# A change to a kernel

A Trainium2 kernel in raw Bass. Each change is traced through the code before it is run; then its result is given, and at the end why.

## The inputs

From the reference program:

~~~python
D_MODEL = 1024
BATCH = 1
SEQ = 256
DEPTH = 4
HEAD_DIM = 64
N_HEADS = D_MODEL // HEAD_DIM
D_FF = 2816
NORM_EPS = 1e-6
N_MIXERS = 3
REL_BUCKETS = 32
REL_MAX_DIST = 1024
QBLK = 128
A_KV_HEADS = 2
A_WINDOW = 128
B_KV_GROUPS = 4
CMP_LEN = 32
CMP_STRIDE = 16
CMP_HIDDEN = 256
SLC_BLK = 64
SLC_TOPK = 16
B_WINDOW = 512
B_QCHUNK = 128
MOBA_BLK = 256
MOBA_TOPK = 3
MOBA_QCHUNK = 64
NEG = -1e30
TINY = 1e-30
A_IN = N_HEADS * HEAD_DIM + 2 * A_KV_HEADS * HEAD_DIM
B_IN = N_HEADS * HEAD_DIM + 6 * B_KV_GROUPS * HEAD_DIM + 3 * N_HEADS
C_IN = 3 * N_HEADS * HEAD_DIM
N_A_LAYERS = (DEPTH + 2) // 3
N_B_LAYERS = (DEPTH + 1) // 3
N_C_LAYERS = DEPTH // 3
DEPTH_2 = 1
GRID_W = 64
N_Q_HEADS = 8
N_KV_HEADS = 2
GQA_GROUP = N_Q_HEADS // N_KV_HEADS
ATTN_W = N_Q_HEADS * HEAD_DIM
KV_W = N_KV_HEADS * HEAD_DIM
Q_BLOCK = 128
ROPE_THETA = 10000.0
SSD_HEAD_DIM = 64
SSD_HEADS = 8
SSD_W = SSD_HEADS * SSD_HEAD_DIM
SSD_GROUPS = 2
HEADS_PER_GROUP = SSD_HEADS // SSD_GROUPS
def setup_inputs(seed=0):
    out = dict(first_inputs(seed))
    for name, value in second_inputs(seed + 1).items():
        if name != "x":
            out[name + "_2"] = value
    return out
def setup_inputs(seed=0):
    import zlib
    import numpy as np
    out = dict(_drawn_inputs(seed))
    spreads = {}
    factors = {'norm_mix_w_2': 8.0,
     'b_gate_2': 8.0,
     'q_norm_w_2': 8.0,
     'k_norm_w_2': 8.0,
     'conv_b_2': 8.0,
     'dt_bias_2': 3.019,
     'd_skip_2': 81.421,
     'ssd_norm_w_2': 8.0,
     'norm_ffn_w_2': 7.272,
     'b_router_group_2': 8.0,
     'b_router_expert_2': 33.271}
    for name, (base, spread) in spreads.items():
        noise = np.random.default_rng([zlib.crc32(name.encode()), seed]).standard_normal(out[name].shape)
        drawn = base * np.exp(spread * noise) if base else spread * noise
        out[name] = __import__('jax').numpy.asarray(drawn.astype(out[name].dtype))
    for name, factor in factors.items():
        out[name] = (out[name] * factor).astype(out[name].dtype)
    return out
~~~

## The kernel

This version passes the check below. Parts that the changes do not touch are left out, as marked.

~~~python
from contextlib import ExitStack
import numpy as np
import concourse.bass as bass
from concourse import mybir
F32 = mybir.dt.float32
F32R = mybir.dt.float32r
I32 = mybir.dt.int32
ALU = mybir.AluOpType
ACT = mybir.ActivationFunctionType
AX = mybir.AxisListType.X
P = 128
SEQ = 256
NT = SEQ // P
D = 1024
KT = D // P
# ... lines 16 to 22 left out
EPS = 1e-6
# ... lines 24 to 26 left out
RING = 3
SLOT = 3 * KT * PAIR
# ... lines 29 to 53 left out
SLOTS = 5 * P
# ... lines 55 to 100 left out
def block_list(which=None):
    blocks = []
    for i in range(4):
        blocks.append(dict(kind="ffn", layer=i, sub=0))
        blocks.append(dict(kind="ABCA"[i], layer=i, j=i // 3))
        blocks.append(dict(kind="ffn", layer=i, sub=1))
    blocks.append(dict(kind="H"))
    blocks.append(dict(kind="moe"))
    return blocks if which is None else [blocks[i] for i in which]
def expert_units():
    slots, units = [], []
    big = iter(range(2 * 4))
    def slot(pos, j):
# ... lines 114 to 116 left out
        for T in tiles:
            units.append(dict(u=len(units), n=n, T=T, e=j // 2, first=j == 0, last=j == 7,
# ... lines 119 to 126 left out
        self.kind = kind
# ... lines 128 to 134 left out
class Semaphores:
    def __init__(self, nc, ctx):
        def some(names):
            return [ctx.enter_context(nc.semaphore(n)) for n in names.split()]
        self.raw0, self.raw1, self.raw2, self.slots_used = \
            some("raw0 raw1 raw2 slots_used")
        self.gain1, self.x_in, self.consts_in = \
            some("gain1 x_in consts_in")
        self.bias_rows_in, self.bias_tab, self.bias_ps, self.bias_sum, self.bias_rows_out, self.bias_in = \
            some("bias_rows_in bias_tab bias_ps bias_sum bias_rows_out bias_in")
# ... lines 145 to 152 stand in the diff
            some("x_tr hk_hi hk_lo r2_ps r2_bc")
        self.gu_hi, self.dn_hi, self.gu_lo, self.dn_lo, self.gu_done, self.silu = \
            some("gu_hi dn_hi gu_lo dn_lo gu_done silu")
        self.gate_cross, self.up_cross, self.gate_sum, self.up_sum = some("gate_cross up_cross gate_sum up_sum")
        self.gate_scaled, self.up_scaled, self.hid_done, self.hid_hi, self.hid_lo, self.down_done = \
            some("gate_scaled up_scaled hid_done hid_hi hid_lo down_done")
        self.proj, self.evac_act, self.evac_dve = \
            some("proj evac_act evac_dve")
        self.scores, self.sbias, self.smax, self.sexp, self.coef, self.psc = \
            some("scores sbias smax sexp coef psc")
        self.pT, self.pT_sb, self.oPV, self.oT_sb = \
            some("pT pT_sb oPV oT_sb")
        self.cmp_small, self.z2, self.gelu, self.chidT_ps = \
            some("cmp_small z2 gelu chidT_ps")
        self.chidT, self.kcb_ps, self.kcb, self.s_cmp, self.cmp_arg, self.cmp_exp = \
            some("chidT kcb_ps kcb s_cmp cmp_arg cmp_exp")
        self.pc, = some("pc")
        self.h_rows, self.h_small, self.h_sq, self.h_rope, self.h_qk_ps, self.h_qT = \
            some("h_rows h_small h_sq h_rope h_qk_ps h_qT")
        self.h_kT, self.h_ao, self.h_conv, self.h_silu, self.h_dtarg = \
            some("h_kT h_ao h_conv h_silu h_dtarg")
        self.h_dtexp, self.h_dta, self.h_acol_ps, self.h_cb_ps, self.h_xt_ps, self.h_row = \
            some("h_dtexp h_dta h_acol_ps h_cb_ps h_xt_ps h_row")
        self.h_acol, self.h_cb, self.h_xtok, self.h_rinv, self.h_ssdT = \
            some("h_acol h_cb h_xtok h_rinv h_ssdT")
        self.h_arg, self.h_exp, self.h_y, self.h_yss, self.h_yn, self.h_yT_ps = \
            some("h_arg h_exp h_y h_yss h_yn h_yT_ps")
        self.h_yT, self.h_so, self.h_merge2, self.h_mT_ps, self.h_mT_act, self.h_mT_dve, self.h_zs = \
            some("h_yT h_so h_merge2 h_mT_ps h_mT_act h_mT_dve h_zs")
        self.h_w_sum, self.h_bias_row = some("h_w_sum h_bias_row")
        self.e_small, self.e_lg, self.e_arg, self.e_exp, self.e_comb = \
            some("e_small e_lg e_arg e_exp e_comb")
        self.e_turn_act, self.e_turn_dve, self.e_x_hi, self.e_x_lo = \
            some("e_turn_act e_turn_dve e_x_hi e_x_lo")
        self.e_group, self.e_count, self.e_order, self.e_place, self.e_gather = \
            some("e_group e_count e_order e_place e_gather")
        self.e_h_hi, self.e_h_lo, self.e_weights_ps, self.e_weights, self.e_rows, self.e_back = \
            some("e_h_hi e_h_lo e_weights_ps e_weights e_rows e_back")
        self.e_gu_half, self.e_hid_tr, self.e_y_hi, self.e_y_lo = \
            some("e_gu_half e_hid_tr e_y_hi e_y_lo")
        self.chain_act, self.chain_dve, self.out_done = \
            some("chain_act chain_dve out_done")
class Program:
    def __init__(self, nc, ins, out, blocks, ctx):
        self.nc, self.ins, self.out, self.blocks = nc, ins, out, blocks
# ... lines 198 to 202 left out
    def number_fills(self):
        fill = 0
        for b in self.blocks:
            b["fill0"] = fill
            fill += {"ffn": NPAIR, "moe": NEXP * DEXP // PAIR, "A": 5, "B": 9, "C": 8, "H": 12}[b["kind"]]
    def map_memory(self):
# ... lines 209 to 222 left out
        self.xs = new("x_scaled", [P, NT, D])
# ... lines 224 to 230 left out
        self.gain = [new(f"gain{i}", [P, D]) for i in range(2)]
# ... lines 232 to 235 left out
        self.hT_hi, self.hT_lo = self.hT_both[:, :, 0, :], self.hT_both[:, :, 1, :]
        self.gu_hi = new("gu_hi", [P, 2, 2 * KT, P], F32R)
        self.gu_lo = new("gu_lo", [P, 2, 2 * KT, P], F32R)
        self.dn_hi = new("down_hi", [P, 2, D], F32R)
        self.dn_lo = new("down_lo", [P, 2, D], F32R)
        self.sg = new("silu_gate", [P, 2, SEQ])
        self.hid = new("hidden", [P, 2, SEQ])
# ... lines 243 to 326 left out
        spare = self.raw_at + 4 * SLOT * ((moe["fill0"] + 2) % RING if moe else 0)
# ... lines 328 to 358 left out
        self.st = new("stats", [P, 64])
# ... lines 360 to 367 left out
        self.psum = self.ctx.enter_context(nc.psum_tensor("psum_all", [P, 8, 512], F32))
        self.ident = self.cst[:, C_ID:C_ID + P]
# ... lines 370 to 376 left out
        self.sem = Semaphores(self.nc, self.ctx)
# ... lines 378 to 380 left out
        ins = self.ins
# ... lines 382 to 446 left out
    def mixer_layout(self, b):
        ins, kind = self.ins, b["kind"]
        loads, items = [], []
        def cols(w, *ranges):
# ... lines 451 to 503 left out
        elif kind == "C":
            w = ins["c_w_in"][0]
            vs, qs, ks = [], [], []
            vs.append(cols(w, (2 * D, 512)))
            for c in range(2):
                qs.append(cols(w, (512 * c, 512)))
                ks.append(cols(w, (D + 512 * c, 512)))
            vs.append(cols(w, (2 * D + 512, 512)))
# ... lines 512 to 524 left out
        else:
            w = ins["w_in_2"][0]
            c0 = H_QK + 128 + SSD_W
            f = cols(w, (c0, 4 * P))
            for t in range(4):
                T(f, t * P, None)
            f = cols(w, (c0 + 4 * P, 2 * P + 2 * SSD_H))
# ... lines 532 to 534 left out
            f = cols(w, (H_QK, 128 + SSD_W))
            N(f, 128, SSD_W, [self.z[:, a, :] for a in range(NT)], silu=True)
            N(f, 0, 128, [self.v[:, a, 0:128] for a in range(NT)])
            f = cols(w, (0, H_QK))
# ... lines 539 to 541 left out
            for g in range(4):
                f = cols(w, (c0 + 512 * g, 512))
# ... lines 544 to 555 left out
        sem = self.sem.chain_dve if name == "dve" else self.sem.chain_act
        ins.then_inc(sem, 1)
        engine.wait_ge(sem, self.chain[name])
    def plink(self, pool, ins):
        self.chain["pool"] += 1
        ins.then_inc(self.sem.mean_sq, 1)
        pool.wait_ge(self.sem.mean_sq, self.chain["pool"])
# ... lines 563 to 565 left out
def stream_weights(K, sp):
    ins = K.ins
    def wait_free(n):
        if n >= RING:
# ... lines 570 to 574 left out
            elif how == "y":
                sp.wait_ge(K.sem.y_done, 4 * (k + 1))
# ... lines 577 to 592 left out
    for b in K.blocks:
        n0 = b["fill0"]
        if b["kind"] == "ffn":
# ... lines 596 to 650 left out
def mixer_parts(K, load, slot):
    cuts = [(0, 3), (3, 6), (6, 8)]
    if load[0] == "cols":
# ... lines 654 to 661 left out
    view = slot[:, 0:nr * width].rearrange("p (r f) -> p r f", r=nr)
    src = w.rearrange("(r p) f -> p r f", p=P)
    third = [(0, nr // 3), (nr // 3, 2 * nr // 3), (2 * nr // 3, nr)]
    return [(view[:, a:b, :], src[:, r0 + a:r0 + b, :]) for a, b in third]
def store_x(K, sp):
# ... lines 667 to 673 stand in the diff
    return b is not None and b["kind"] == "ffn"
def x_order(b):
# ... lines 676 to 687 stand in the diff
    nc = K.nc
    n = ss.shape[1]
    v, y, t = (K.nt[:, i, 0:n] for i in range(3))
    def link(i):
        K.link(dve, "dve", i)
    link(nc.vector.tensor_scalar(v, ss, inv_n, EPS, ALU.mult, ALU.add))
# ... lines 694 to 702 left out
PRE_SS, PRE_V, PRE_R, POST_SS, POST_V, POST_R = 16, 20, 24, 32, 36, 40
def pool_pre(K, pool, b):
    nc, n, st = K.nc, b["n"], K.st
    v = st[:, PRE_V:PRE_V + NT]
    pool.wait_ge(K.sem.x_sq, 4 * (n + 1))
    K.plink(pool, nc.gpsimd.tensor_tensor(v, st[:, PRE_SS:PRE_SS + NT], st[:, PRE_SS + NT:PRE_SS + 2 * NT], ALU.add))
    K.plink(pool, nc.gpsimd.tensor_scalar(v, v, 1.0 / D, EPS, ALU.mult, ALU.add))
    nc.gpsimd.tensor_tensor(st[:, PRE_R:PRE_R + NT], v, K.minus_half.to_broadcast([P, NT]), ALU.pow)\
        .then_inc(K.sem.r_pre, NT)
def pool_post(K, pool, b):
    if not has_post(b):
        return
# ... lines 715 to 724 stand in the diff
def y_half(K, h, a):
    return K.psum[:, 2 * a + h, :]
def half(h):
    return slice(h * 512, (h + 1) * 512)
def act_x_square(K, act, b, h, a):
    wait_x(K, act, b, h, a)
    K.nc.scalar.activation(K.xs[:, a, half(h)], K.x[:, a, half(h)], ACT.Square,
                           accum_out=K.st[:, PRE_SS + NT * h + a:PRE_SS + NT * h + a + 1]).then_inc(K.sem.x_sq, 1)
# ... lines 733 to 764 stand in the diff
    K.nc.vector.scalar_tensor_tensor(out=K.hT_lo[:, k, :], in0=turned_k(K, k), scalar=g,
                                     in1=K.hT_hi[:, k, :].bitcast(F32), op0=ALU.mult, op1=ALU.subtract)\
        .then_inc(K.sem.hk_lo, 1)
def dve_into_folded(K, dve, prev, b):
    if prev is None:
        for k in range(4):
            dve_low_h(K, dve, b, k)
        dve_lo_gu(K, dve, 0, b["fill0"] % RING, b["tile0"] + 1)
        for k in range(4, KT):
# ... lines 774 to 790 stand in the diff
    f, T0, F0 = b["t"], b["tile0"], b["fill0"]
    def high(k):
        g = K.gcol[:, f * KT + k:f * KT + k + 1]
        act.wait_ge(K.sem.x_tr, KT * f + k + 1)
        K.nc.scalar.activation(K.hT_hi[:, k, :] if folds(b) else K.hT[:, k, :], turned_k(K, k), ACT.Copy, scale=g)\
            .then_inc(K.sem.hk_hi, 1)
    if prev is None:
        act.wait_ge(K.sem.gcol, 1)
        for k in range(4):
            high(k)
        for h, a in x_order(b):
            act_x_square(K, act, b, h, a)
        act_split_gu(K, act, 0, F0 % RING, 16 * (F0 + 1))
        for k in range(4, KT):
            high(k)
        act_split_gu(K, act, 1, F0 % RING, 16 * (F0 + 1))
        act_split_dn(K, act, 0, F0 % RING, 16 * (F0 + 1), None)
# ... lines 808 to 825 stand in the diff
        K.nc.tensor.matmul(K.psum[:, 7, SEQ:2 * SEQ], K.ident, K.cst[:, 0:SEQ], start=True, stop=True)
# ... lines 827 to 840 stand in the diff
        ins = K.nc.tensor.matmul(K.psum[:, 4, a * P:(a + 1) * P],
                                 K.st[:, PRE_R + a:PRE_R + a + 1].to_broadcast([P, P]), K.ident,
                                 start=True, stop=True)
    ins.then_inc(K.sem.r2_ps, 1)
def pool_gains(K, pool, b):
    n = b["n"]
# ... lines 847 to 853 stand in the diff
def raw_gu(K, slot, t):
    r = K.raw[:, slot, :] if isinstance(slot, int) else K.raw[:, bass.ds(slot, 1), :].rearrange("p a s -> p (a s)")
    return r[:, 0:2 * KT * PAIR].rearrange("p (k f) -> p k f", f=PAIR)[:, :, t * P:(t + 1) * P]
def raw_dn(K, slot, t):
    r = K.raw[:, slot, :] if isinstance(slot, int) else K.raw[:, bass.ds(slot, 1), :].rearrange("p a s -> p (a s)")
    o = 2 * KT * PAIR + t * D
    return r[:, o:o + D]
def act_split_gu(K, act, t, slot, landed):
    act.wait_ge(K.sem_raw[0], landed)
    act.wait_ge(K.sem_raw[1], landed)
    K.nc.scalar.activation(K.gu_hi[:, t, :, :], raw_gu(K, slot, t), ACT.Copy).then_inc(K.sem.gu_hi, 1)
# ... lines 865 to 869 left out
def dve_lo_gu(K, dve, t, slot, done):
    dve.wait_ge(K.sem.gu_hi, done)
    K.nc.vector.tensor_tensor(K.gu_lo[:, t, :, :], raw_gu(K, slot, t), K.gu_hi[:, t, :, :].bitcast(F32),
                              ALU.subtract).then_inc(K.sem.gu_lo, 1)
# ... lines 874 to 877 left out
def act_ffn(K, act, b):
    nc, T0, F0, n = K.nc, b["tile0"], b["fill0"], b["n"]
# ... lines 880 to 883 left out
    def silu(t, done, free, first=False):
        gate, up = (0, 2) if first else (4 + 2 * t, 5 + 2 * t)
# ... lines 886 to 891 left out
        nc.scalar.activation(K.sg[:, t, :], K.sg[:, t, :], ACT.Silu).then_inc(K.sem.silu, 1)
    s0, s1 = F0 % RING, (F0 + 1) % RING
    silu(0, T0 + 1, T0 if T0 else None, first=True)
# ... lines 895 to 914 left out
    after = K.blocks[n + 1] if n + 1 < len(K.blocks) else None
# ... lines 916 to 918 left out
    if folds(after):
# ... lines 920 to 923 left out
    if folds(after):
        split_gu(1, F1 % RING, 16 * (F1 + 1))
def dve_ffn(K, dve, b):
    nc, T0, F0 = K.nc, b["tile0"], b["fill0"]
# ... lines 928 to 931 left out
    def times_up(t, done, first=False):
        gate, up = (K.psum[:, 0, 0:SEQ], K.psum[:, 2, 0:SEQ]) if first else \
            (K.psum[:, 4 + 2 * t, 0:SEQ], K.psum[:, 5 + 2 * t, 0:SEQ])
        dve.wait_ge(K.sem.gate_cross, done)
        nc.vector.tensor_tensor(K.sg[:, t, :], gate, K.cross[:, 0, :], ALU.add).then_inc(K.sem.gate_sum, 1)
        dve.wait_ge(K.sem.gate_sum, done)
        nc.vector.tensor_tensor(K.sg[:, t, :], K.sg[:, t, :], K.r2_bc[:, :], ALU.mult).then_inc(K.sem.gate_scaled, 1)
# ... lines 939 to 944 left out
        nc.vector.tensor_tensor(K.hid[:, t, :], K.sg[:, t, :], K.us[:, t, :], ALU.mult).then_inc(K.sem.hid_done, 1)
    def lo_hid(t, done):
        dve.wait_ge(K.sem.hid_hi, done)
        nc.vector.tensor_tensor(K.hid_lo[:, t, :], K.hid[:, t, :], K.hid_hi[:, t, :].bitcast(F32),
# ... lines 949 to 951 left out
    times_up(0, T0 + 1, first=True)
# ... lines 953 to 969 left out
    after = K.blocks[b["n"] + 1] if b["n"] + 1 < len(K.blocks) else None
# ... lines 971 to 974 left out
    if folds(after):
# ... lines 976 to 978 left out
    if folds(after):
        lo_gu(1, F1 % RING, T1 + 2)
def pool_ffn(K, pool, b):
    nc, T0 = K.nc, b["tile0"]
    def high(t, done, dn_free):
        pool.wait_ge(K.sem.hid_done, done)
        if dn_free is not None:
            pool.wait_ge(K.sem.down_done, dn_free)
        nc.gpsimd.tensor_tensor(K.hid_hi[:, t, :], K.hid[:, t, :], K.one.to_broadcast([P, SEQ]), ALU.mult)\
            .then_inc(K.sem.hid_hi, 1)
    high(0, T0 + 1, None)
    high(1, T0 + 2, None)
    with pool.Fori(1, b["pairs"]) as i:
        t0, tm, t1, t2 = (pool.snap(i * 2 + (T0 + k)) for k in (0, -1, 1, 2))
        high(0, t1, tm)
        high(1, t2, t0)
def pe_ffn(K, pe, b):
    nc, T0, f = K.nc, b["tile0"], b["f"]
    def products(out, t, j, k):
        w_hi, w_lo = K.gu_hi[:, t, j, :], K.gu_lo[:, t, j, :]
        nc.tensor.matmul(out, w_hi, K.hT_both[:, k, :, :].rearrange("p c s -> p (c s)"), start=k == 0, stop=False)
        return nc.tensor.matmul(out[:, 0:SEQ], w_lo, K.hT_hi[:, k, :], start=False, stop=k == KT - 1)
    def first_tile():
# ... lines 1002 to 1012 stand in the diff
                ins = products(K.psum[:, 2 * part, :], 0, part * KT + k, k)
        ins.then_inc(K.sem.gu_done, 1)
    def gate_up(t, lo_done, bank_free, rstd=False):
        pe.wait_ge(K.sem.gu_lo, lo_done)
        if bank_free is not None:
            pe.wait_ge(K.sem.up_sum, bank_free)
# ... lines 1019 to 1025 stand in the diff
    def down(t, lo_done, first=False, last=False):
        pe.wait_ge(K.sem.dn_lo, lo_done)
        pe.wait_ge(K.sem.hid_lo, lo_done)
        for a in range(NT):
            h_hi, h_lo = (h[:, t, a * P:(a + 1) * P] for h in (K.hid_hi, K.hid_lo))
            for half in range(2):
                out = K.psum[:, 2 * a + half, :]
                d_hi, d_lo = (d[:, t, half * 512:(half + 1) * 512] for d in (K.dn_hi, K.dn_lo))
                nc.tensor.matmul(out, h_hi, d_hi, start=first, stop=False)
                nc.tensor.matmul(out, h_hi, d_lo, start=False, stop=False)
                ins = nc.tensor.matmul(out, h_lo, d_hi, start=False, stop=last)
                if last:
                    ins.then_inc(K.sem.y_done, 1)
# ... lines 1039 to 1041 left out
    gate_up(1, T0 + 2, None, rstd=True)
    down(0, T0 + 1, first=True)
# ... lines 1044 to 1052 left out
    pe.wait_ge(K.sem.y_done, 4 * (b["n"] + 1))
    pe.nop().then_inc(K.sem.down_done, 1)
def wait_evac(K, eng, b, q):
    it = b["items"][q]
    eng.wait_ge(K.sem.evac_act if it["by"] == "act" else K.sem.evac_dve, it["ev"])
def units_of(b):
# ... lines 1059 to 1063 left out
    for u, (a, quad, s) in enumerate(order):
        scored = s < 2
        units.append(dict(a=a, quad=quad, s=s, si=si if scored else None, q=u, u=u, stage=u // 8, first=True, last=True,
# ... lines 1067 to 1073 left out
def pe_mixer(K, pe, b):
# ... lines 1075 to 1085 left out
        it, bank = items[q], item_bank(q)
# ... lines 1087 to 1101 left out
    def scores(x):
# ... lines 1103 to 1106 left out
        for t in range(2):
            for half in range(2):
                hs = slice(half * HD, (half + 1) * HD)
# ... lines 1110 to 1114 left out
    def transposes(x):
# ... lines 1116 to 1118 left out
        if x["si"] is None:
            pe.wait_ge(K.sem.pc, NT)
            for r in range(4):
                ins = nc.tensor.transpose(K.psum[0:N_CMP, 4, r * P:(r + 1) * P],
                                          K.pc[:, x["a"], h0 + r, :], K.ident)
        else:
            pe.wait_ge(K.sem.psc, S0 + x["si"] + 1)
            for j in range(x["nk"] // P):
                for r in range(4):
                    ins = nc.tensor.transpose(K.psum[:, 4 + j, r * P:(r + 1) * P],
                                              K.SQ(x)[:, r, j * P:(j + 1) * P], K.ident)
# ... lines 1130 to 1137 left out
        bank, nj = 6 + u % 2, x["nk"] // P
        for half in range(2):
# ... lines 1140 to 1164 left out
        a, half = first_half[g]
# ... lines 1166 to 1171 left out
        ins = output(0, a, half)
        if g == 3:
            ins.then_inc(K.sem.slots_used, 1)
    keep_clock(K, KEEP_LAST)
    pe_turn_x(K, pe, b, 0)
    for k in range(KT):
        if k == 3:
            pe.wait_ge(K.sem.hk_hi, KT * turn + k + 1)
            pe_turn_x(K, pe, b, 1)
        pe.wait_ge(K.sem.hk_hi, KT * turn + k + 1)
# ... lines 1182 to 1207 left out
    for a in range(NT):
        for half in range(2):
            output(1, a, half).then_inc(K.sem.y_done, 1)
def dve_mixer(K, dve, b):
    nc, kind, units, items = K.nc, b["kind"], b["units"], b["items"]
# ... lines 1213 to 1215 left out
        it, bank = items[q], item_bank(q)
# ... lines 1217 to 1229 left out
                    ins = nc.vector.tensor_tensor(K.kT[to * HD:(to + 1) * HD, it["both"] + h, :],
                                                  K.psum[h * HD:(h + 1) * HD, bank, 0:SEQ],
                                                  K.r2_bc[h * HD:(h + 1) * HD, :], ALU.mult)
# ... lines 1233 to 1301 left out
    nc, kind, units, items = K.nc, b["kind"], b["units"], b["items"]
# ... lines 1303 to 1368 left out
def pool_compress_loads(K, pool, b):
    nc, ins = K.nc, K.ins
    if b["n"]:
        pool.wait_ge(K.sem.y_done, 4 * b["n"])
# ... lines 1373 to 1439 left out
def pe_compress(K, pe, b, step):
# ... lines 1441 to 1454 left out
    if step == 2:
        pe.wait_ge(K.sem.gelu, 1)
        for kv in range(2):
            for j in range(2):
                o = (2 * kv + j) * M
                ins = nc.tensor.transpose(K.psum[:, 2, o:o + M], K.chid[0:M, kv, j * P:(j + 1) * P],
                                          K.ident[0:M, 0:M])
# ... lines 1462 to 1464 left out
        for half in range(2):
# ... lines 1466 to 1474 left out
    if step == 4:
        pe.wait_ge(K.sem.kcb, 1)
        for a in range(NT):
            for h in range(NH):
                g, hs = h // (NH // G_B), slice((h % 2) * HD, (h % 2 + 1) * HD)
# ... lines 1480 to 1484 left out
def sp_hybrid_tables(K, sp, b):
    nc, ins = K.nc, K.ins
    if b["n"]:
        sp.wait_ge(K.sem.y_done, 4 * (b["n"] - 1))
# ... lines 1489 to 1493 left out
        sp.dma_start(K.cbias[:, :], ins["conv_b_2"][0].rearrange("(t p) -> p t", p=P)).then_inc(K.sem.h_small, 16)
    for dst, src in ((K.dtb[:, :], ins["dt_bias_2"]), (K.alog[:, :], ins["a_log_2"])):
        sp.dma_start(dst, src.rearrange("o r h -> o (r h)").to_broadcast([P, 2 * SSD_H])).then_inc(K.sem.h_small, 16)
    for dst, src, n in ((K.dskip[:, :], ins["d_skip_2"], SSD_H), (K.qkw[:, 0, :], ins["q_norm_w_2"], HD),
                        (K.qkw[:, 1, :], ins["k_norm_w_2"], HD), (K.ssdw[:, :], ins["ssd_norm_w_2"], SSD_W)):
# ... lines 1499 to 1505 stand in the diff
TRI = C_TRI - C_FIRST
HEAD_ITEMS = ((14, 15), (16,), (), (17,), (), (18,), (), (19,))
UNIT_ITEMS = ((20,), (21,), (22,), (23,), (), ())
def hybrid_bank(q):
    return (0, 2, 3, 1, 5)[q] if q < 5 else item_bank(q)
# ... lines 1511 to 1514 left out
def tri(K, way, jt, i0=0, i1=SEQ):
# ... lines 1516 to 1521 left out
def pe_hybrid(K, pe, b):
# ... lines 1523 to 1533 left out
        it, bank = items[q], hybrid_bank(q)
# ... lines 1535 to 1557 left out
    def state_products():
        pe.wait_ge(K.sem.h_silu, CONV_T)
        wait_evac(K, pe, b, 3)
        for jt in range(NT):
            for g in range(2):
                hs = slice(g * HD, (g + 1) * HD)
# ... lines 1564 to 1567 left out
        for a in range(NT):
            for t in range(4):
                ins = nc.tensor.transpose(K.psum[:, 6 + a, t * P:(t + 1) * P], K.xT[:, t, a * P:(a + 1) * P], K.ident)
# ... lines 1571 to 1602 left out
    def turn_qk():
# ... lines 1604 to 1606 left out
        for t in range(5):
            for a in range(NT):
                bank, o = (0, 0) if t == 4 else (4 + t // 2, t % 2 * SEQ)
                ins = nc.tensor.transpose(K.psum[:, bank, o + a * P:o + (a + 1) * P], K.qk[:, a, t * P:(t + 1) * P],
                                          K.ident)
        ins.then_inc(K.sem.h_qk_ps, 1)
    def scores(x):
# ... lines 1614 to 1618 left out
        for t in range(2):
            for half in range(2):
                hs = slice(half * HD, (half + 1) * HD)
# ... lines 1622 to 1625 left out
    def transposes(x):
# ... lines 1627 to 1630 left out
        for j in range(NT):
            for r in range(4):
                ins = nc.tensor.transpose(K.psum[:, 4 + j, r * P:(r + 1) * P],
                                          scores_of(K, x)[:, r, j * P:(j + 1) * P], K.ident)
# ... lines 1635 to 1643 left out
        for half in range(2):
# ... lines 1645 to 1663 left out
    def turn_merged(a):
        pe.wait_ge(K.sem.h_merge2, a + 1)
        for k in range(KT):
            ins = nc.tensor.transpose(K.psum[:, 4 + 2 * a + k // 4, k % 4 * P:(k % 4 + 1) * P],
                                      K.xs[:, a, k * P:(k + 1) * P], K.ident)
        ins.then_inc(K.sem.h_mT_ps, 1)
    def output(a, h):
# ... lines 1671 to 1675 left out
        ins.then_inc(K.sem.y_done, 1)
    keep_clock(K, KEEP_LAST)
    pe_turn_x(K, pe, b, 0)
    for k in range(KT):
        if k == 3:
            pe.wait_ge(K.sem.hk_hi, KT * turn + k + 1)
            pe_turn_x(K, pe, b, 1)
        pe.wait_ge(K.sem.hk_hi, KT * turn + k + 1)
# ... lines 1684 to 1736 left out
    pe.wait_ge(K.sem.y_done, 4 * (b["n"] + 1))
    pe.nop().then_inc(K.sem.slots_used, 1)
def dve_hybrid(K, dve, b):
# ... lines 1740 to 1916 left out
    for a in range(NT):
# ... lines 1918 to 1920 left out
        nc.vector.tensor_tensor(K.xs[:, a, :], K.xs[:, a, :], K.gates[:, a, D:], ALU.add).then_inc(K.sem.h_merge2, 1)
# ... lines 1922 to 1928 left out
def act_hybrid(K, act, b):
    nc, units, items = K.nc, b["units"], b["items"]
    U0, S0 = b["unit0"], b["sunit0"]
    def evacuate_tokens(q):
        it = items[q]
        act.wait_ge(K.sem.proj, b["item0"] + q + 1)
        nc.scalar.activation(it["dst"], K.psum[:, hybrid_bank(q), 0:it["n"]], ACT.Silu if it.get("silu") else ACT.Copy,
                             scale=K.st[:, PRE_R + it["a"]:PRE_R + it["a"] + 1]).then_inc(K.sem.evac_act, 1)
# ... lines 1937 to 1939 left out
    def decays(h):
        act.wait_ge(K.sem.h_arg, h + 1)
        for n, (way, jt, i0, i1) in enumerate(SSD_PARTS):
            part = K.dec[:, h % 2, n, i0:i1]
# ... lines 1944 to 1980 left out
    for h in range(SSD_H):
# ... lines 1982 to 1985 left out
        if h == 0:
# ... lines 1987 to 1989 left out
            for a in range(NT):
                nc.scalar.activation(K.xs[:, a, 0:H_QK], K.qk[:, a, :], ACT.Square).then_inc(K.sem.h_sq, 1)
# ... lines 1992 to 2006 left out
    for part in range(2):
# ... lines 2008 to 2023 left out
    nc, ins = K.nc, K.ins
# ... lines 2025 to 2049 left out
def pe_route(K, pe, b):
    nc = K.nc
    keep_clock(K, KEEP_LAST)
    for h in range(2):
        for a in range(NT):
            wait_x(K, pe, b, h, a)
            for k in range(4 * h, 4 * h + 4):
                ins = nc.tensor.transpose(turned_x(K, k)[:, a * P:(a + 1) * P], K.x[:, a, k * P:(k + 1) * P], K.ident)
                if a == 1:
                    ins.then_inc(K.sem.x_tr, 1)
# ... lines 2060 to 2078 left out
    for big in (True, False):
        for k in range(KT):
            if k >= 4:
                pe.wait_ge(K.sem.e_h_lo, k - 3 if big else k + 1)
            cols = slice(0, SEQ) if big else slice(SEQ, SLOTS)
# ... lines 2084 to 2088 left out
def act_route(K, act, b):
# ... lines 2090 to 2092 left out
    for k in range(4):
        act.wait_ge(K.sem.x_tr, KT * b["t"] + (k | 1) + 1)
# ... lines 2095 to 2107 left out
def dve_route(K, dve, b):
# ... lines 2109 to 2111 left out
    for k in range(4, KT):
        dve.wait_ge(K.sem.x_tr, KT * b["t"] + (k | 1) + 1)
# ... lines 2114 to 2136 left out
        ins = nc.vector.tensor_tensor(hot, tmp, wide(t1), ALU.is_equal)
# ... lines 2138 to 2203 left out
    nc.vector.tensor_copy(K.wt[:, :, 4], K.st[:, PRE_R:PRE_R + NT]).then_inc(K.sem.e_comb, 1)
# ... lines 2205 to 2211 left out
def act_hi_expert(K, act, b, n, t, free=None):
# ... lines 2213 to 2215 left out
    K.nc.scalar.activation(K.ge_hi[:, t, :, :, :].rearrange("p k g f -> p g k f"), raw_expert(K, b, n, t), ACT.Copy)\
        .then_inc(K.sem.gu_hi, 1)
def dve_lo_expert(K, dve, b, n, t):
    dve.wait_ge(K.sem.gu_hi, b["tile0"] + 2 * n + t + 1)
    K.nc.vector.tensor_tensor(K.ge_lo[:, t, :, :, :].rearrange("p k g f -> p g k f"), raw_expert(K, b, n, t),
                              K.ge_hi[:, t, :, :, :].rearrange("p k g f -> p g k f").bitcast(F32), ALU.subtract)\
        .then_inc(K.sem.gu_lo, 1)
def gate_up_bank(K, u):
    bank = K.psum[:, 6 + u % 2, :].rearrange("p (t g f) -> p t g f", t=2, g=2)
# ... lines 2225 to 2228 left out
    nc, T0, units, F0 = K.nc, b["tile0"], b["units"], b["fill0"]
# ... lines 2230 to 2273 left out
    nc, T0, units, F0 = K.nc, b["tile0"], b["units"], b["fill0"]
# ... lines 2275 to 2324 left out
def pe_experts(K, pe, b):
    nc, T0, units = K.nc, b["tile0"], b["units"]
# ... lines 2327 to 2331 left out
    def gate_up(x, t):
        u, n = x["u"], x["n"]
        pe.wait_ge(K.sem.gu_lo, T0 + 2 * n + t + 1)
# ... lines 2335 to 2337 left out
        for k in range(KT):
            h_hi, h_lo = tokens(x["T"], k)
            w_hi, w_lo = (w[:, t, k, :, :].rearrange("p g f -> p (g f)") for w in (K.ge_hi, K.ge_lo))
            nc.tensor.matmul(out, h_hi, w_hi, start=k == 0, stop=False)
            nc.tensor.matmul(out, h_hi, w_lo, start=False, stop=False)
            ins = nc.tensor.matmul(out, h_lo, w_hi, start=False, stop=k == KT - 1)
        ins.then_inc(K.sem.e_gu_half if t == 0 else K.sem.gu_done, 1)
    def turn(x):
        u = x["u"]
        pe.wait_ge(K.sem.hid_done, T0 + u + 1)
        for r in range(2):
            ins = nc.tensor.transpose(K.psum[:, 6 + u % 2, r * P:(r + 1) * P], K.hid[:, u % 2, r * P:(r + 1) * P], K.ident)
        ins.then_inc(K.sem.e_hid_tr, 1)
    def down(x):
# ... lines 2352 to 2354 left out
        if x["first"] and T > 2:
            pe.wait_ge(K.sem.e_y_lo, 2 * (order.index(T - 1) + 1))
        for r in range(2):
            h_hi, h_lo = (h[:, u % 2, r * P:(r + 1) * P] for h in (K.hid_hi, K.hid_lo))
            for h in range(2):
                out = K.psum[:, out_banks(T) + h, :]
                d_hi, d_lo = (d[:, r, half(h)] for d in (K.dn_hi, K.dn_lo))
                nc.tensor.matmul(out, h_hi, d_hi, start=x["first"] and r == 0, stop=False)
# ... lines 2363 to 2365 left out
    def scatter(T):
        pe.wait_ge(K.sem.e_y_lo, 2 * (order.index(max(T, 1)) + 1))
        for a in range(NT):
            for h in range(2):
# ... lines 2370 to 2373 left out
                if T == order[-1]:
                    ins.then_inc(K.sem.y_done, 1)
# ... lines 2376 to 2380 left out
    for x in units:
        u = x["u"]
        gate_up(x, 0)
        if u == 1:
# ... lines 2385 to 2391 left out
            for a in range(NT):
                ins = nc.tensor.matmul(K.psum[:, 4, a * P:(a + 1) * P], K.slot[:, a:a + 1].to_broadcast([P, P]), K.ident,
# ... lines 2394 to 2424 left out
def act_start(K, act):
    for i, row in enumerate(K.gain_rows):
        act.dma_start(K.gain[0][i * KT:(i + 1) * KT, 0:P], row.rearrange("(k p) -> k p", p=P))\
# ... lines 2428 to 2436 left out
def pe_start(K, pe):
# ... lines 2438 to 2440 left out
    K.nc.tensor.transpose(K.psum[:, 3, 0:rows], K.gain[0][0:rows, 0:P], K.ident[0:rows, 0:rows])\
# ... lines 2442 to 2466 left out
def build(nc, ins, out, blocks):
    ctx = ExitStack()
    with ctx:
        K = Program(nc, ins, out, blocks, ctx)
# ... lines 2471 to 2477 left out
        def _(act):
            act_start(K, act)
            for b in blocks:
                prev = blocks[b["n"] - 1] if b["n"] else None
                after = blocks[b["n"] + 1] if b["n"] + 1 < len(blocks) else None
                if folds(b):
                    act_into_turned(K, act, prev, b)
# ... lines 2485 to 2488 left out
                else:
                    act_into_turned(K, act, prev, b)
# ... lines 2491 to 2494 left out
                    for t in range(2 if folds(after) else 0):
                        act_split_gu(K, act, t, after["fill0"] % RING, 16 * (after["fill0"] + 1))
                act_y_squares(K, act, b)
        @block.vector
        def _(dve):
            dve_start(K, dve)
            for b in blocks:
                prev = blocks[b["n"] - 1] if b["n"] else None
                after = blocks[b["n"] + 1] if b["n"] + 1 < len(blocks) else None
                if folds(b):
# ... lines 2505 to 2525 stand in the diff
            for b in blocks:
                if b["kind"] == "moe":
                    pool_router_loads(K, pool, b)
                pool_pre(K, pool, b)
                pool_gains(K, pool, b)
# ... lines 2531 to 2544 left out
        def _(pe):
            pe_start(K, pe)
            for b in blocks:
# ... lines 2548 to 2577 left out
~~~

## The check

Each version is built for the chip and then run in the instruction-level simulator with its race detector on. The run must end, and the outputs must be finite and agree with the reference within bounds. A version can fail by a data race, a semaphore race, a deadlock, NaN or inf, wrong values, a read of memory that it has not written, or a refusal by the build. The simulator fills memory that was never written with NaN and refuses most reads of bytes that still belong to an earlier tile.

## Change 1, to the kernel above

~~~diff
--- before.py
+++ after.py
@@ -145,8 +145,8 @@
         self.bias_product, self.bias_turned, self.sinks_in = \
             some("bias_product bias_turned sinks_in")
         self.mean_sq, = some("mean_sq")
-        self.y_done, self.y_sq, self.r_post, self.y_scaled, self.x_new = \
-            some("y_done y_sq r_post y_scaled x_new")
+        self.y_done, self.y_sq, self.r_post, self.y_scaled, self.x_first, self.x_left, self.x_right, self.v_post = \
+            some("y_done y_sq r_post y_scaled x_first x_left x_right v_post")
         self.x_sq, self.r_pre = some("x_sq r_pre")
         self.gains_in, self.gains_ps, self.gcol = some("gains_in gains_ps gcol")
         self.x_tr, self.hk_hi, self.hk_lo, self.r2_ps, self.r2_bc = \
@@ -667,7 +667,7 @@
     out = K.out[0].rearrange("(a p) d -> p a d", p=P)
     for h, a in x_order(None):
         cols = slice(h * 512, (h + 1) * 512)
-        sp.wait_ge(K.sem.x_new, x_count(K, len(K.blocks), h, a))
+        sp.wait_ge(K.sem.x_right if h else K.sem.x_left, 2 * (len(K.blocks) - 1) + a + 1)
         sp.dma_start(out[:, a, cols], K.x[:, a, cols]).then_inc(K.sem.out_done, 16)
     sp.wait_ge(K.sem.out_done, 64)
 def folds(b):
@@ -676,12 +676,9 @@
     if b is not None:
         return [(h, a) for h in range(2) for a in range(NT)]
     return [(h, a) for a in range(NT) for h in range(2)]
-def x_count(K, n, h, a):
-    b = K.blocks[n] if n < len(K.blocks) else None
-    return 4 * (n - 1) + x_order(b).index((h, a)) + 1
 def wait_x(K, eng, b, h, a):
     if b["n"]:
-        eng.wait_ge(K.sem.x_new, x_count(K, b["n"], h, a))
+        eng.wait_ge(K.sem.x_right if h else K.sem.x_left, 2 * (b["n"] - 1) + a + 1)
     else:
         eng.wait_ge(K.sem.x_in, 16)
 def dve_rstd(K, dve, dst, ss, inv_n, factor=1.0):
@@ -715,10 +712,12 @@
     nc, st = K.nc, K.st
     for a in range(NT):
         v = st[:, POST_V + a:POST_V + a + 1]
+        pool.wait_ge(K.sem.y_sq, 4 * b["p"] + 2 * a + 1)
+        nc.gpsimd.tensor_scalar(v, st[:, POST_SS + 2 * a:POST_SS + 2 * a + 1], D * EPS, None, ALU.add)\
+            .then_inc(K.sem.v_post, 1)
+        pool.wait_ge(K.sem.v_post, NT * b["p"] + a + 1)
         pool.wait_ge(K.sem.y_sq, 4 * b["p"] + 2 * a + 2)
-        K.plink(pool, nc.gpsimd.tensor_tensor(v, st[:, POST_SS + 2 * a:POST_SS + 2 * a + 1],
-                                              st[:, POST_SS + 2 * a + 1:POST_SS + 2 * a + 2], ALU.add))
-        K.plink(pool, nc.gpsimd.tensor_scalar(v, v, 1.0 / D, EPS, ALU.mult, ALU.add))
+        K.plink(pool, nc.gpsimd.tensor_tensor(v, v, st[:, POST_SS + 2 * a + 1:POST_SS + 2 * a + 2], ALU.add))
         nc.gpsimd.tensor_tensor(st[:, POST_R + a:POST_R + a + 1], v, K.minus_half, ALU.pow).then_inc(K.sem.r_post, 1)
 def has_post(b):
     return b["kind"] not in ("H", "moe")
@@ -733,32 +732,68 @@
 def act_y_squares(K, act, b):
     if not has_post(b):
         return
+    spare = [area[:, :, :].rearrange("p t s -> p (t s)") for area in (K.sg, K.hid)]
     for a in range(NT):
         for h in range(2):
+            if 4 * b["p"] + 2 * a + h >= 2:
+                act.wait_ge(K.sem.y_sq, 4 * b["p"] + 2 * a + h - 1)
             act.wait_ge(K.sem.y_done, 4 * b["n"] + 2 * a + h + 1)
-            K.nc.scalar.activation(K.xs[:, a, half(h)], y_half(K, h, a), ACT.Square,
+            K.nc.scalar.activation(spare[h], y_half(K, h, a), ACT.Square,
                                    accum_out=K.st[:, POST_SS + 2 * a + h:POST_SS + 2 * a + h + 1])\
                 .then_inc(K.sem.y_sq, 1)
-def dve_scale_y(K, dve, b, h, a):
+def dve_gain_y(K, dve, b, h, a):
+    root_d = D ** 0.5
     dve.wait_ge(K.sem.gain1, 16 * (b["p"] + 1))
+    dve.wait_ge(K.sem.y_sq, 4 * b["p"] + 2 * a + h + 1)
+    K.nc.vector.scalar_tensor_tensor(out=K.xs[:, a, half(h)], in0=y_half(K, h, a),
+                                     scalar=root_d * (0.5 if b["kind"] == "ffn" else 1.0), in1=K.gain[1][:, half(h)],
+                                     op0=ALU.mult, op1=ALU.mult).then_inc(K.sem.y_scaled, 1)
+def dve_add_left(K, dve, b, a, first):
+    cols = slice(0, P) if first else slice(P, 512)
+    x = K.x[:, a, cols]
+    dve.wait_ge(K.sem.y_scaled, 4 * b["p"] + 2 * a + 1)
     dve.wait_ge(K.sem.r_post, NT * b["p"] + a + 1)
-    K.nc.vector.scalar_tensor_tensor(out=K.xs[:, a, half(h)], in0=y_half(K, h, a),
-                                     scalar=K.st[:, POST_R + a:POST_R + a + 1], in1=K.gain[1][:, half(h)],
-                                     op0=ALU.mult, op1=ALU.mult).then_inc(K.sem.y_scaled, 1)
-def dve_add_y(K, dve, b, h, a):
+    K.nc.vector.scalar_tensor_tensor(out=x, in0=K.xs[:, a, cols], scalar=K.st[:, POST_R + a:POST_R + a + 1],
+                                     in1=x, op0=ALU.mult, op1=ALU.add)\
+        .then_inc(K.sem.x_first if first else K.sem.x_left, 1)
+def dve_add_right(K, dve, b, a):
+    x = K.x[:, a, half(1)]
+    dve.wait_ge(K.sem.y_scaled, 4 * b["p"] + 2 * a + 2)
+    dve.wait_ge(K.sem.r_post, NT * b["p"] + a + 1)
+    K.nc.vector.scalar_tensor_tensor(out=x, in0=K.xs[:, a, half(1)], scalar=K.st[:, POST_R + a:POST_R + a + 1],
+                                     in1=x, op0=ALU.mult, op1=ALU.add).then_inc(K.sem.x_right, 1)
+def dve_add_plain(K, dve, b, h, a):
     x = K.x[:, a, half(h)]
-    if has_post(b):
-        after = K.blocks[b["n"] + 1]
-        dve.wait_ge(K.sem.y_scaled, 4 * b["p"] + x_order(after).index((h, a)) + 1)
-        K.nc.vector.scalar_tensor_tensor(out=x, in0=K.xs[:, a, half(h)], scalar=0.5 if b["kind"] == "ffn" else 1.0,
-                                         in1=x, op0=ALU.mult, op1=ALU.add).then_inc(K.sem.x_new, 1)
+    dve.wait_ge(K.sem.y_done, 4 * b["n"] + 2 * a + h + 1)
+    K.nc.vector.tensor_tensor(x, x, y_half(K, h, a), ALU.add).then_inc(K.sem.x_right if h else K.sem.x_left, 1)
+def dve_update_most(K, dve, prev):
+    if prev["kind"] == "ffn":
+        dve_gain_y(K, dve, prev, 0, 0)
+        dve_gain_y(K, dve, prev, 1, 0)
+        dve_gain_y(K, dve, prev, 0, 1)
+        dve_gain_y(K, dve, prev, 1, 1)
+        dve_add_left(K, dve, prev, 0, True)
+        dve_add_left(K, dve, prev, 1, True)
+        dve_add_left(K, dve, prev, 0, False)
+        dve_add_left(K, dve, prev, 1, False)
     else:
-        dve.wait_ge(K.sem.y_done, 4 * b["n"] + 2 * a + h + 1)
-        K.nc.vector.tensor_tensor(x, x, y_half(K, h, a), ALU.add).then_inc(K.sem.x_new, 1)
-def dve_update(K, dve, b, h, a):
-    if has_post(b):
-        dve_scale_y(K, dve, b, h, a)
-    dve_add_y(K, dve, b, h, a)
+        dve_gain_y(K, dve, prev, 0, 0)
+        dve_gain_y(K, dve, prev, 1, 0)
+        dve_add_left(K, dve, prev, 0, True)
+        dve_add_left(K, dve, prev, 0, False)
+        dve_add_right(K, dve, prev, 0)
+        dve_gain_y(K, dve, prev, 0, 1)
+        dve_gain_y(K, dve, prev, 1, 1)
+        dve_add_left(K, dve, prev, 1, True)
+        dve_add_left(K, dve, prev, 1, False)
+def dve_update(K, dve, prev, b):
+    if has_post(prev):
+        dve_update_most(K, dve, prev)
+        for a in range(0 if prev["kind"] == "ffn" else 1, NT):
+            dve_add_right(K, dve, prev, a)
+    else:
+        for h, a in x_order(b):
+            dve_add_plain(K, dve, prev, h, a)
 def dve_low_h(K, dve, b, k):
     g = K.gcol[:, b["t"] * KT + k:b["t"] * KT + k + 1]
     dve.wait_ge(K.sem.hk_hi, KT * b["t"] + k + 1)
@@ -774,17 +809,14 @@
             dve_low_h(K, dve, b, k)
         dve_lo_gu(K, dve, 1, b["fill0"] % RING, b["tile0"] + 2)
     else:
-        dve_update(K, dve, prev, 0, 0)
-        dve_update(K, dve, prev, 0, 1)
-        dve_scale_y(K, dve, prev, 1, 0)
+        dve_update_most(K, dve, prev)
         dve_low_h(K, dve, b, 0)
         dve_low_h(K, dve, b, 1)
-        dve_add_y(K, dve, prev, 1, 0)
-        dve_low_h(K, dve, b, 2)
-        dve_scale_y(K, dve, prev, 1, 1)
-        dve_low_h(K, dve, b, 3)
-        dve_add_y(K, dve, prev, 1, 1)
-        for k in range(4, KT):
+        if prev["kind"] == "ffn":
+            dve_add_right(K, dve, prev, 0)
+            dve_low_h(K, dve, b, 2)
+        dve_add_right(K, dve, prev, 1)
+        for k in range(3 if prev["kind"] == "ffn" else 2, KT):
             dve_low_h(K, dve, b, k)
     dve_lo_dn(K, dve, 0, b["fill0"] % RING, b["tile0"] + 1)
 def act_into_turned(K, act, prev, b):
@@ -808,18 +840,20 @@
     else:
         if folds(b):
             act_split_dn(K, act, 0, F0 % RING, 16 * (F0 + 1), T0 - 1 if folds(prev) else None)
-        act_x_square(K, act, b, 0, 0)
         for k in range(4):
             high(k)
+        act_x_square(K, act, b, 0, 0)
         act_x_square(K, act, b, 0, 1)
         act_x_square(K, act, b, 1, 0)
-        for k in range(4, KT):
-            high(k)
+        high(4)
+        high(5)
         act_x_square(K, act, b, 1, 1)
+        high(6)
+        high(7)
     act.wait_ge(K.sem.r2_ps, f + 1)
     K.nc.scalar.activation(K.r2_bc[:, :], K.psum[:, 4, 0:SEQ], ACT.Copy).then_inc(K.sem.r2_bc, 1)
 def turned_k(K, k):
-    return K.psum[:, 4 + k % 4, (k // 4) * SEQ:(k // 4 + 1) * SEQ]
+    return K.psum[:, (4, 5, 6, 7, 1, 3, 4, 5)[k], (k // 4) * SEQ:(k // 4 + 1) * SEQ]
 KEEP_LAST, KEEP_TURN, KEEP_MIX = 5, 1, 17
 def keep_clock(K, count):
     for _ in range(count):
@@ -827,14 +861,18 @@
 def pe_turn_x(K, pe, b, h):
     if b["n"] == 0:
         pe.wait_ge(K.sem.consts_in, 16)
-    for a in range(NT):
-        if h == 0 and a == 1 and b["n"]:
-            keep_clock(K, KEEP_TURN)
-        wait_x(K, pe, b, h, a)
-        for k in range(4 * h, 4 * h + 4):
-            ins = K.nc.tensor.transpose(turned_k(K, k)[:, a * P:(a + 1) * P], K.x[:, a, k * P:(k + 1) * P], K.ident)
-            if a == 1:
-                ins.then_inc(K.sem.x_tr, 1)
+    if h == 1:
+        wait_x(K, pe, b, 1, 1)
+    for k0, k1 in ((0, 1), (1, 4)) if h == 0 and b["n"] else ((4 * h, 4 * h + 4),):
+        for a in range(NT):
+            if k0 == 0 and k1 == 1:
+                pe.wait_ge(K.sem.x_first, 2 * (b["p"] - 1) + a + 1)
+            else:
+                wait_x(K, pe, b, h, a)
+            for k in range(k0, k1):
+                ins = K.nc.tensor.transpose(turned_k(K, k)[:, a * P:(a + 1) * P], K.x[:, a, k * P:(k + 1) * P], K.ident)
+                if a == 1:
+                    ins.then_inc(K.sem.x_tr, 1)
 def pe_rstd_rows(K, pe, b):
     pe.wait_ge(K.sem.r_pre, NT * (b["n"] + 1))
     for a in range(NT):
@@ -847,7 +885,8 @@
     nc = K.nc
     if has_post(b):
         if n:
-            pool.wait_ge(K.sem.x_new, 4 * n)
+            pool.wait_ge(K.sem.x_left, 2 * n)
+            pool.wait_ge(K.sem.x_right, 2 * n)
         else:
             pool.wait_ge(K.sem.gcol, 1)
         nc.gpsimd.dma_start(K.gain[1][:, :], b["post_gain"].to_broadcast([P, D])).then_inc(K.sem.gain1, 16)
@@ -1002,11 +1041,18 @@
         if b["n"]:
             keep_clock(K, KEEP_LAST)
         pe_turn_x(K, pe, b, 0)
-        for k in range(KT):
-            if k == 0:
-                pe.wait_ge(K.sem.gu_lo, T0 + 1)
+        pe.wait_ge(K.sem.gu_lo, T0 + 1)
+        pe.wait_ge(K.sem.hk_hi, KT * b["t"] + 1)
+        for part in range(2):
+            out, w_hi, w_lo = K.psum[:, 2 * part, :], K.gu_hi[:, 0, part * KT, :], K.gu_lo[:, 0, part * KT, :]
+            nc.tensor.matmul(out[:, 0:SEQ], w_hi, K.hT_hi[:, 0, :], start=True, stop=False)
+            nc.tensor.matmul(out[:, 0:SEQ], w_lo, K.hT_hi[:, 0, :], start=False, stop=False)
+        pe.wait_ge(K.sem.hk_lo, KT * f + 1)
+        for part in range(2):
+            nc.tensor.matmul(K.psum[:, 2 * part, SEQ:], K.gu_hi[:, 0, part * KT, :], K.hT_lo[:, 0, :],
+                             start=False, stop=False)
+        for k in range(1, KT):
             if k == 3:
-                pe.wait_ge(K.sem.hk_lo, KT * f + k + 1)
                 pe_turn_x(K, pe, b, 1)
             pe.wait_ge(K.sem.hk_lo, KT * f + k + 1)
             for part in range(2):
@@ -1019,7 +1065,7 @@
         for part in range(2):
             out = K.psum[:, 4 + 2 * t + part, :]
             for k in range(KT):
-                if rstd and part == 0 and k == 4:
+                if rstd and part == 0 and k == 2:
                     pe_rstd_rows(K, pe, b)
                 ins = products(out, t, part * KT + k, k)
         ins.then_inc(K.sem.gu_done, 1)
@@ -1499,7 +1545,8 @@
         sp.dma_start(dst, src.to_broadcast([P, n])).then_inc(K.sem.h_small, 16)
 def pool_gate_bias(K, pool, b):
     if b["n"]:
-        pool.wait_ge(K.sem.x_new, 4 * b["n"])
+        pool.wait_ge(K.sem.x_left, 2 * b["n"])
+        pool.wait_ge(K.sem.x_right, 2 * b["n"])
     K.nc.gpsimd.dma_start(K.bgrow[:, :], K.ins["b_gate_2"][0:1, :]).then_inc(K.sem.h_bias_row, 16)
 H_SMALL = 16 * (CONV_T + 1 + 2 + 4)
 SSD_PARTS = ((0, 0, 0, SEQ), (1, 0, 0, P), (0, 1, P, SEQ), (1, 1, 0, SEQ))
@@ -2505,21 +2552,18 @@
                     dve_into_folded(K, dve, prev, b)
                     dve_ffn(K, dve, b)
                 elif b["kind"] == "moe":
-                    for h, a in x_order(b):
-                        dve_update(K, dve, prev, h, a)
+                    dve_update(K, dve, prev, b)
                     dve_route(K, dve, b)
                     dve_experts(K, dve, b)
                 else:
-                    for h, a in x_order(b):
-                        dve_update(K, dve, prev, h, a)
+                    dve_update(K, dve, prev, b)
                     if b["kind"] == "H":
                         dve_hybrid(K, dve, b)
                     else:
                         dve_mixer(K, dve, b)
                     for t in range(2 if folds(after) else 0):
                         dve_lo_gu(K, dve, t, after["fill0"] % RING, after["tile0"] + t + 1)
-            for h, a in x_order(None):
-                dve_update(K, dve, blocks[-1], h, a)
+            dve_update(K, dve, blocks[-1], None)
         @block.gpsimd
         def _(pool):
             pool.wait_ge(K.sem.consts_in, 16)
~~~

### Trace

1. The diff, hunk by hunk.
- Semaphores: `x_new` goes; `x_first`, `x_left`, `x_right`, `v_post` arrive.
- `store_x`, `wait_x`: counts become 2 per block per half.
- `pool_post`: adds `D * EPS` to the first sum, then the second sum, then the power; POST columns of `st`.
- `act_y_squares`: scratch output moves from `xs` to `sg`/`hid`, with a wait on `y_sq`.
- DVE update: gain first into `xs`, then the row scale and the add, left half split at column 128.
- `dve_into_folded`, `act_into_turned`: reordered.
- `turned_k`: banks 4,5,6,7,1,3,4,5. `pe_turn_x`: k=0 goes first on `x_first`.
- `first_tile`: k=0 split by hi and lo; the rstd rows move to k=2.
- Gain and gate-bias loads wait on both halves; the DVE main loop calls the new `dve_update`.

2. Semaphore names. The printed list comes to about 139 after the change, against the 256 on the core, of which some are reserved. Every `x_new` printed in the diff is replaced.

3. Arithmetic of the post norm. Before: r = (ss/D + eps)^-0.5. Now v = ss0 + D·eps, then + ss1, so r' = (ss + D·eps)^-0.5 = r/√D. `dve_gain_y` multiplies by `root_d` and by 0.5 for an ffn, and the adds multiply by `POST_R`. The product is unchanged.

4. Pool chain. `v_post` gets two increments per post block, and its wait is `NT*p + a + 1`: 1, 2 for p=0, then 3, 4. Only Pool increments it. The second add goes through `plink`, whose count is kept in `K.chain["pool"]`, so one link fewer is counted consistently. The power follows a completed wait. The new `tensor_scalar` has scalars `D*EPS, None` and op `ALU.add` in the positions used by the older call; its operands are SBUF.

5. Does the squares scratch overwrite live data? `spare` is two [P, 512] F32 views, matching a [P, 512] `y_half`. Let c = 4p+2a+h. At c=2 the wait is `y_sq >= 1`, which covers c=0, the last writer of `spare[0]`; at c=3 it is 2. So reuse is ordered.
For an ffn, the first `y_done` follows `down(1, ..., last=True)`, which waits `hid_lo`. That follows `hid_hi` and `hid_done`, so the reads of `sg` and `hid` by DVE and Pool are over. The next `sg` write by DVE follows its four `y_sq` waits in `dve_gain_y`.
Whether a mixer overlays `sg` or `hid` is in the left-out memory map. The visible Pool loop runs `pool_pre`, which waits `x_sq`, before the left-out block body, so work there follows the squares.

6. DVE counts. In both branches the gains run (h0,a0), (h1,a0), (h0,a1), (h1,a1), giving `y_scaled` 4p+1 to 4p+4. Left a waits 4p+2a+1, hence 1 and 3; right a waits 2 and 4. All match their producers.
`x_left` rises twice per update, on the second part of the left half only. The first part is earlier on the same FIFO queue. `x_right`: after an ffn both come outside `dve_update_most`; after a mixer, right 0 comes inside and right 1 outside. In `dve_add_plain` both orders visit a=0 before a=1 within each half. So `2*(n-1)+a+1` fits for n=1, for the middle blocks and for `store_x` with n = len(blocks).

7. `x_first` count. Only blocks with a post norm increment it, twice each. PE waits `2*(b["p"]-1)+a+1`, and only from `pe_turn_x` with n > 0. For n=1, p=1: values 1 and 2. For H all twelve earlier blocks have a post norm, so with `p` as the running count the values are 23 and 24. The assignment of `p` is left out. `moe` uses `pe_route`, which needs only `wait_x`.

8. k=0 turns early. It reads x columns 0:128 while DVE writes 128:512: disjoint bytes. k=1..3 use `wait_x`, hence `x_left`. `act_x_square` overwrites `xs` only after the matching add has read it, since it waits `x_left` or `x_right`.

9. PSUM banks 1 and 3. These hold y (h=1). `pe_turn_x` for h=1 first runs `wait_x(K, pe, b, 1, 1)`, which follows every gain read of y, and ACT's squares precede those gains by `y_sq`. Banks 0 and 2 are written by `first_tile` after `x_first` for a=1, also after all four gains. For n=0 `pe_start` used bank 3; ACT waits `gcol` before high(0), so its evacuation precedes the turn.

10. PSUM banks 4 and 5, reused by k=6 and k=7. In the ffn the turn is at k=3, after iteration k=2 waited `hk_lo >= KT*f+3`. DVE and ACT have then read k=0..2, so banks 4, 5 and 6 are free. DVE may still read bank 7 for k=3, and no turn writes it. While ACT reads bank 1 for k=4, PE writes banks 3, 4 and 5: no shared bank. In mixers and H the visible wait at k==3 is `hk_hi` for four, covering ACT's reads.
Could a mixer projection already occupy bank 1 or 3? `hybrid_bank` gives 0,2,3,1 for its first items. Matmuls into 3 or 1 before k=3 would have collided with unread y already, which suggests the early loop uses 0 and 2; the lines are left out, so a residue stays.

11. The order of ACT reads against the rstd rows. `act_x_square(1,1)` now precedes high(6) and high(7), so `r_pre` no longer implies bank 4 has been read. In the ffn, `pe_rstd_rows` sits in `gate_up(1)`, after `first_tile` waited `hk_lo` for all eight. Its bank 4 write is safe; `gate_up(1)` itself fills banks 6 and 7. The mixer placement is left out.

12. k=0 split matmuls. The first has `start=True` on columns 0:256 of the bank. By the Trainium skill's PSUM page that clears the written bits of the whole 2 KiB bank on the touched quadrants, without altering data. The later `hT_lo` product to `[SEQ:]` with `start=False` therefore overwrites there, and no start intervenes in banks 0 or 2 (the turns use 1,3,4,5). From k=1 the full-width products accumulate. hi·hi, lo·hi and hi·lo are all present once, as before. The waits are `hk_hi` 1, then `hk_lo` 1.

13. Deadlock. After an ffn DVE does low 0, 1, right 0, low 2, right 1, low 3 onward; PE needs low 2 and then right 1 to turn h=1. After a mixer: low 0, 1, right 1, low 2. ACT issues high 0..3 before its squares, so low 0..2 have their inputs. high(4) and high(5) wait on PE turns that need only DVE's right adds. For n=0 DVE runs low 0..3 and `lo_gu`, and ACT splits after high(3); PE's `gu_lo` wait resolves. No cycle appears.

14. Gain reload. The DMA into `gain[1]` waits `x_left` and `x_right` at 2n, after all gain reads. The new DVE operation has one PSUM tensor and one SBUF tensor, both starting at partition 0, which the PSUM page's single-PSUM-input warning allows.

15. Weighing. No printed line yields a fault. The riskiest new access is the turn into banks 1 and 3, closed by `wait_x(K, pe, b, 1, 1)`. The residue is left-out mixer banks and overlays of `sg` and `hid`, where a race would be the likeliest failure. The forecast is a pass.

Verdict before the run: it passes the check (chance of passing: 75 in 100).

### Result

The version passed the check. It also gave the right result on a Trainium2 chip.

## Why change 1 passed

A near version failed with a data race:

~~~text
PsumBankConflict: PSUM bank conflict (core 0): Activation READ(psum_all) and the earlier PE WRITE(psum_all) both use PSUM bank 1, partitions 0-31, and nothing orders them: the earlier instruction is PE instruction #30 and engine Activation is only synchronized with PE instructions through #29.
Prior Instruction I-8677 :  PE Matmult out=[dt.float32@psum_all_set+896:[[4096, 128], [1, 128]]] in=[dt.float32@consts_sb_152_set:[[318, 128], [1, 128]], dt.float32@x_res_49_set+1664:[[2048, 128], [1, 128]]] start_tensor_calc=True stop_tensor_calc=True is_transpose=True tile_size=(128, 128) tile_position=(0, 0)  update:S[x_tr]++1
[cut]
~~~

From that version to this one:

~~~diff
--- before.py
+++ after.py
@@ -854,7 +854,5 @@
     K.nc.scalar.activation(K.r2_bc[:, :], K.psum[:, 4, 0:SEQ], ACT.Copy).then_inc(K.sem.r2_bc, 1)
 def turned_k(K, k):
-    if k < 4:
-        return K.psum[:, 4 + k, 0:SEQ]
-    return K.psum[:, 1 if k < 6 else 3, k % 2 * SEQ:(k % 2 + 1) * SEQ]
+    return K.psum[:, (4, 5, 6, 7, 1, 3, 4, 5)[k], (k // 4) * SEQ:(k // 4 + 1) * SEQ]
 KEEP_LAST, KEEP_TURN, KEEP_MIX = 5, 1, 17
 def keep_clock(K, count):
~~~

The change moves k=4 and k=5 of turned half 1 out of banks 4 and 5 into banks 1 and 3, and k=6 and k=7 into banks 4 and 5, and the easiest break is two engines meeting in one PSUM bank. In `pe_turn_x` each k increments `x_tr` at a=1, so ACT may read k while PE still turns k+1.

`turned_k` in the passing version gives k=4..7 the banks 1, 3, 4, 5, all different, so ACT's read of k=4 in bank 1 meets the writes of the turns k=5, 6 and 7 only in 3, 4, 5.

The near version put k=4 and k=5 both in bank 1. Its message names PE #30. The output offset 896 is bank 1, column 384, and the x offset 1664 is a=1, column 640, so the write is k=5 at a=1. ACT was synchronized only through #29, the k=4 turn. The read is likely `high(4)`, waiting `x_tr` at `KT * f + 5`.

The deciding rule is in the message (one bank and partitions, unordered) and the PSUM page: bank × quadrant, disjoint columns included.

Reusing 4 and 5 for k=6, 7 is safe because the second turn comes after `hk_lo` reaches `KT * f + 3` in the ffn, and after `hk_hi` reaches `KT * turn + 4` in the mixers.

The near version on the chip: not run.

The trace in hindsight. Step 10 decided it: "While ACT reads bank 1 for k=4, PE writes banks 3, 4 and 5", exactly the pairing the near version broke. Step 15 ranks the wait for y first; that protects banks 1 and 3 from the old y, not from this conflict.

Step 13 is false in "need only DVE's right adds": the turn also follows `hk_lo` at `KT*f+3` in the ffn, or `hk_hi` at `KT*turn+4` in the mixers. ACT has issued those highs already, so no cycle results.

Steps 5, 7, 9, 10 and 11 rest partly on left-out lines: overlays of `sg` and `hid`, the assignment of `p`, the `gcol` producer, mixer banks and rstd placement. The pass shows no fault there in the simulator; the chip run gave the right result.

When a change reassigns PSUM banks for tiles signalled one by one, check that no tile still being written shares a bank and quadrant with a tile already released to another engine, even in disjoint columns, unless the writer is ordered after that engine's reads or those reads are ordered after that write.
